# A change to a kernel

A Trainium2 kernel in raw Bass. Each change is traced through the code before it is run; then its result is given, and at the end why.

## The inputs

From the reference program:

~~~python
D_MODEL = 1024
BATCH = 1
SEQ = 512
DEPTH = 1
GRID_W = 64
CTX_LEN = 256
MIX_W = D_MODEL
NA_HEADS = 8
NA_HEAD_DIM = 64
NA_W = NA_HEADS * NA_HEAD_DIM
NA_KH = 8
NA_KW = 16
SGU_GROUPS = 8
SGU_W = MIX_W - NA_W
SGU_GROUP_DIM = SGU_W // SGU_GROUPS
SGU_CHUNK = 128
IN_COLS = 3 * NA_W + 2 * SGU_W
N_GROUPS = 4
EXPERTS_PER_GROUP = 4
N_EXPERTS = N_GROUPS * EXPERTS_PER_GROUP
TOP_K = 2
D_EXPERT = D_MODEL // 2
N_MOD = 6
EPS = 1e-6
DEPTH_2 = 2
D_MIX = D_MODEL
D_CONV = D_MIX // 4
D_LRU = D_MIX // 4
D_ATTN = D_MIX // 2
CONV_KERNEL = 31
LRU_HEADS = 4
LRU_HEAD_DIM = D_LRU // LRU_HEADS
LRU_CONV = 4
LRU_C = 8.0
HEAD_DIM = 64
N_Q_HEADS = D_ATTN // HEAD_DIM
N_KV_HEADS = 2
GQA_REP = N_Q_HEADS // N_KV_HEADS
KV_DIM = N_KV_HEADS * HEAD_DIM
WINDOW = 128
BLOCK = 128
REL_BUCKETS = 32
REL_MAX_DIST = 128
D_FF = 2816
ALPHA = (2.0 * DEPTH_2) ** 0.25
BETA = (8.0 * DEPTH_2) ** -0.25
LN_EPS = 1e-5
D_IN = 2 * D_CONV + 2 * D_LRU + D_ATTN + 2 * KV_DIM
def setup_inputs(seed=0):
    out = dict(first_inputs(seed))
    for name, value in second_inputs(seed + 1).items():
        if name != "x":
            out[name + "_2"] = value
    return out
def setup_inputs(seed=0):
    import zlib
    import numpy as np
    out = dict(_drawn_inputs(seed))
    spreads = {}
    factors = {'q_gain': 8.0,
     'k_gain': 8.0,
     'rpb': 8.0,
     'sgu_ln': 200.0,
     'sgu_b': 200.0,
     'out_gain': 16.587,
     'rg_b': 200.0,
     're_b': 200.0,
     'conv_dw_b_2': 8.0,
     'conv_ln_g_2': 3.138,
     'conv_ln_b_2': 8.0,
     'lru_conv_b_2': 3.857,
     'lru_ba_2': 64.0,
     'lru_bx_2': 31.638,
     'attn_sinks_2': 23.436,
     'rg_w': 2.889,
     're_w': 3.533,
     'w1': 2.746,
     'rel_bias_2': 2.782}
    for name, (base, spread) in spreads.items():
        noise = np.random.default_rng([zlib.crc32(name.encode()), seed]).standard_normal(out[name].shape)
        drawn = base * np.exp(spread * noise) if base else spread * noise
        out[name] = __import__('jax').numpy.asarray(drawn.astype(out[name].dtype))
    for name, factor in factors.items():
        out[name] = (out[name] * factor).astype(out[name].dtype)
    return out
~~~

## The kernel

This version passes the check below. Parts that the changes do not touch are left out, as marked.

~~~python
import concourse.bass as bass
from concourse import mybir
from contextlib import ExitStack
import numpy as np
import math
f32 = mybir.dt.float32
f32r = mybir.dt.float32r
ALU = mybir.AluOpType
ACT = mybir.ActivationFunctionType
AX = mybir.AxisListType
ds = bass.ds
P = 128
SEQ = 512
D = 1024
KC = D // P
TB = SEQ // P
# ... lines 17 to 19 left out
FC = D_FF // P
# ... lines 21 to 29 left out
CONV_K = 31
LRU_K = 4
LRU_C = 8.0
QH = 8
BAND = 2 * P
# ... lines 35 to 37 left out
DIST = 3 * P
# ... lines 39 to 42 left out
NB_ROWS = 8
GRID = 64
KW = 16
RP = 2 * GRID - 1
# ... lines 47 to 53 stand in the diff
GROUPS, EPG, EXPERTS = 4, 4, 16
D_EXP = 512
MAX_BLOCKS = 23
# ... lines 57 to 59 left out
class Tile:
    def __init__(self, at, pairs=0):
        self.at, self.pairs, self.slot = at, pairs, at % 2
    def plus(self, n):
        return self.at + n + 2 * self.pairs
    def loads(self):
        return 16 * (self.at // 2 + 1) + 16 * self.pairs
class DistanceRows:
    def __init__(self, nc, room, sem, A, PS):
        self.nc, self.A, self.PS = nc, A, PS
        self.rows = nc.dram_tensor("dist_rows", [QH, P, DIST], f32, kind="Internal").ap()
# ... lines 71 to 78 left out
    def stores(self, sp):
        sp.wait_ge(self.ready, 1)
        sp.dma_start(self.rows.rearrange("h (g r) w -> (h g) r w", g=P // QH), self.by_dist.unsqueeze(1).to_broadcast([P, QH, DIST])).then_inc(self.stored, 16)
# ... lines 82 to 95 left out
def shared(nc, ctx):
    S = Shared()
    sb = lambda n, shape, dt=f32: ctx.enter_context(nc.sbuf_tensor(n, shape, dt))
    sem = lambda n: ctx.enter_context(nc.semaphore(n))
    S.xtok = sb("xtok", [P, TB, D])
    S.xT_hi = sb("xT_hi", [P, KC, SEQ], f32r)
    S.xT_lo = sb("xT_lo", [P, KC, SEQ], f32r)
    S.raw = sb("w_raw", [P, 4, D])
    S.whi = sb("w_part_hi", [P, 2, D], f32r)
    S.wlo = sb("w_part_lo", [P, 2, D], f32r)
    S.ident = sb("identity", [P, P])
    S.PS = ctx.enter_context(nc.psum_tensor("PS", [P, 8, 512], f32))
    S.w_loaded = [sem("w_loaded0"), sem("w_loaded1")]
    S.w_hi, S.w_lo, S.w_used = sem("w_hi_ready"), sem("w_lo_ready"), sem("w_used")
    return S
def first_block(nc, ctx0, S, A, stop=None):
    xtok, xT_hi, xT_lo, raw, whi, wlo, ident, PS = S.xtok, S.xT_hi, S.xT_lo, S.raw, S.whi, S.wlo, S.ident, S.PS
    w_loaded, w_hi, w_lo, w_used = S.w_loaded, S.w_hi, S.w_lo, S.w_used
    ctx = ctx0.enter_context(ExitStack())
    own_sems = []
    def sem(n):
        own_sems.append(nc.alloc_semaphore(n))
        return own_sems[-1]
    def sb(c, n, shape, dt=f32):
        return c.enter_context(nc.sbuf_tensor(n, shape, dt))
# ... lines 121 to 124 left out
    def split_hi(t):
        nc.scalar.wait_ge(w_loaded[t.slot], t.loads())
        if t.plus(-1) > 0:
            nc.scalar.wait_ge(w_used, t.plus(-1))
        nc.scalar.activation(whi[:, t.slot, :], raw[:, t.slot, :], ACT.Copy).then_inc(w_hi, 1)
    def split_lo(t):
        nc.vector.wait_ge(w_hi, t.plus(1))
        nc.vector.tensor_tensor(wlo[:, t.slot, :], raw[:, t.slot, :], whi[:, t.slot, :].bitcast(f32), ALU.subtract).then_inc(w_lo, 1)
# ... lines 133 to 138 left out
    ga_row = sb(ctx, "ga_row", [P, D])
    modT = sb(ctx, "modT", [P, 2, KC, 2])
    eps6 = sb(ctx, "eps6", [P, 1])
# ... lines 142 to 149 stand in the diff
    s_in, s_c, s_cb, s_scb = sem("x_loaded"), sem("c_loaded"), sem("c_silu"), sem("c_bcast")
    ADA_LOADS = ((0, 4), (4, 8), (8, 12), (12, 14), (14, 16))
    s_aw = [sem(f"ada_w{k}") for k in range(len(ADA_LOADS))]
# ... lines 153 to 159 stand in the diff
    nbt = sb(under, "nb_bias", [P, 8, 3 * WIN])
    xn = nbt[:, :, :].rearrange("p h n -> p (h n)").rearrange("p (b n) -> p b n", n=D)
    ada = ExitStack()
# ... lines 163 to 169 stand in the diff
    a_whi, a_wlo = (t[:, :, :].rearrange("p k n -> p (k n)").rearrange("p (s n) -> p s n", n=D) for t in (xT_hi, xT_lo))
    w_in_cols = [0, 1, 2, 3, 4, 1, 2]
    def w_in_tile(sp, n):
        load_tile(sp, Tile(n), A["w_in"][0, n % 4 * 2 * P:(n % 4 + 1) * 2 * P, w_in_cols[n // 4] * HALF:(w_in_cols[n // 4] + 1) * HALF].rearrange("(k p) n -> p k n", p=P))
# ... lines 174 to 176 left out
    EARLY, LATE = (0, 1, 4, 5), (2, 3, 6, 7)
    rows_bank = (2, 6)
    with nc.Block() as block:
# ... lines 180 to 187 stand in the diff
                w_in_tile(sp, n)
            sp.dma_start(xn[:, TB:, :], A["ctx"][0].rearrange("(b p) d -> p b d", p=P)).then_inc(s_ctx, 16)
        @block.gpsimd
# ... lines 191 to 197 stand in the diff
            def rows_out(n):
                act.wait_ge(a_used, KC * (n + 1) - WHOLE)
                nc.scalar.activation(five_rows[0:4, n, :], PS[0:4, rows_bank[n]:rows_bank[n] + 2, :].rearrange("p a n -> p (a n)"), ACT.Copy).then_inc(s_rows, 1)
            act.dma_start(ident[:, :], A["ident"]).then_inc(s_in, 16)
            act.dma_start(cond_sum[:, :], A["cond_sum"]).then_inc(s_in, 16)
            for n in range(2):
                act.dma_start(five_rows[4:5, n, :], A["b_ada"][0:1, n * D:(n + 1) * D]).then_inc(s_brow, 16)
            act.wait_ge(s_c, 16)
# ... lines 206 to 235 stand in the diff
            def section_out(n):
                dve.wait_ge(s_wide, n + 1)
                src = PS[:, rows_bank[n], 0:2 * KC].rearrange("p (c v) -> p c v", v=2)
# ... lines 239 to 241 left out
            dve.wait_ge(s_rt, 1)
            V.reciprocal(ssum[:, 0:TB], ssum[:, 0:TB])
            dve.drain().then_inc(s_rt, 1)
            for b in range(2, TB):
                V.tensor_scalar(xn[:, b, :], xtok[:, b, :], ssum[:, b:b + 1], None, ALU.mult).then_inc(s_xn, 1)
            for q in pieces:
                p = q - WHOLE
                dve.wait_ge(a_hi, p + 1)
# ... lines 250 to 255 stand in the diff
            def turned(n):
                pe.wait_ge(s_rows, n + 1)
# ... lines 258 to 262 left out
            pe.wait_ge(s_rps, 1)
            pe.wait_ge(s_aw[0], 16)
# ... lines 265 to 275 stand in the diff
                pe.wait_ge(a_lo, p + 1)
                for part in (a_whi, a_wlo):
# ... lines 278 to 283 stand in the diff
    ada.close()
    keep = ctx.enter_context(ExitStack())
# ... lines 286 to 292 left out
    k_tok = sb(proj, "k_tok", [P, TB + CB_, HALF])
    sqb = raw[:, 2:4, :].rearrange("p a n -> p (a n)").rearrange("p (b n) -> p b n", n=HALF)
# ... lines 295 to 301 stand in the diff
    HC = (hc_hi, hc_lo)
    def chunk(i):
        kc, of_ctx = i % KC, i // KC
# ... lines 305 to 307 left out
    def modulate_act(act, i):
        src, b, s, (hi, _), full = chunk(i)
        if i not in EARLY:
            act.wait_ge(tr1, LATE.index(i) + 1 if i < KC else i // 2 * 2 + 2 - len(EARLY))
        if i % 2 == 0:
            if i >= 2:
                act.wait_ge(rd1, i - 1)
            nc.scalar.activation(full, src, ACT.Identity, bias=b, scale=s)
        nc.scalar.activation(hi, src, ACT.Identity, bias=b, scale=s).then_inc(hi1, 1)
    def modulate_dve(dve, i):
# ... lines 318 to 324 left out
        nc.vector.tensor_tensor(lo, full, hi.bitcast(f32), ALU.subtract).then_inc(rd1, 1)
    tr1, hi1, rd1, evac1 = sem("h_tr"), sem("h_hi"), sem("h_ready"), sem("proj_evac")
# ... lines 327 to 342 left out
    with nc.Block() as block:
        @block.sync
        def _(sp):
            sp.dma_start(ln_row[:, :], A["sgu_ln"][0].partition_broadcast(P)).then_inc(s_row, 16)
            sp.dma_start(qk_gain[:, :], A["qk_gainT"]).then_inc(s_row, 16)
            for s, (sec, _) in enumerate(late):
                sp.dma_start(late_bias[late_on(s), :], A["b_ada"][0:1, sec * D:(sec + 1) * D]).then_inc(s_brow, 16)
            for n in range(2, N_WIN):
                w_in_tile(sp, n)
                if n - 2 < len(LATE_AT):
                    for p in range(late_from[n - 2], late_from[n - 1]):
# ... lines 354 to 356 left out
                        sp.dma_start(late_raw[:, p % LATE_RING, :], A["w_ada"][0, kc * P:(kc + 1) * P, sec * D:(sec + 1) * D]).then_inc(s_aw[p % LATE_RING], 16)
# ... lines 358 to 362 left out
        def _(pool):
            nc.gpsimd.memset(ones_p[:, :], 1.0)
# ... lines 365 to 381 stand in the diff
            pool.wait_ge(s_vst, 16)
        @block.tensor
        def _(pe):
            for kc in LATE:
# ... lines 386 to 392 stand in the diff
                if g == 0:
                    pe.wait_ge(rd1, 2 * kp + 2)
                if n == 2:
                    pe.wait_ge(rd1, KC)
                    pe.wait_ge(s_nx, 1)
                    for kc in range(KC):
                        for b in range(CB_):
                            last = nc.tensor.transpose(PS[:, 4 + kc // 2, (kc % 2 * CB_ + b) * P:(kc % 2 * CB_ + b + 1) * P], xn[:, TB + b, kc * P:(kc + 1) * P], ident[:, :])
                        last.then_inc(tr1, 1)
                if n == 4:
                    pe.wait_ge(rd1, 2 * KC)
                pe.wait_ge(w_lo, t.plus(1))
                if kp == 0 and g >= 2:
# ... lines 406 to 414 stand in the diff
                    s = LATE_TURN[n]
                    pe.wait_ge(s_rps, 2)
                    pe.wait_ge(s_rows, 2 + s + 1)
                    pe.wait_ge(evac1, g)
                    for h in range(2):
                        last = nc.tensor.matmul(PS[:, late_banks(n).start + h, :], ones_p[:, :], late_sums[s % 2][:, h * HALF:(h + 1) * HALF], start=True, stop=True)
# ... lines 421 to 428 stand in the diff
            act.wait_ge(s_ctx, 16)
            for b in range(CB_):
                nc.scalar.activation(hc_lo[:, 4 * b:4 * b + 4, :].rearrange("p a n -> p (a n)"), xn[:, TB + b, :], ACT.Square, accum_out=ssum[:, TB + b:TB + b + 1])
            act.drain()
            nc.scalar.activation(ssum[:, TB:TB + CB_], ssum[:, TB:TB + CB_], ACT.Sqrt, bias=eps6[:, 0:1], scale=1.0 / D).then_inc(s_cr, 1)
            dst = [(q_tok[:, :, :], ACT.Copy), (k_tok[:, 0:TB, :], ACT.Copy), (v_tok[:, 0:TB, :], ACT.Copy), (ug[:, :, :], ACT.Gelu_apprx_tanh),
                   (vs[:, :, :], ACT.Gelu_apprx_tanh), (k_tok[:, TB:, :], ACT.Copy), (v_tok[:, TB:, :], ACT.Copy)]
            for g in range(7):
                for kp in range(4):
# ... lines 438 to 443 left out
                    if kp == 2 and g in (1, 2, 6):
# ... lines 445 to 447 left out
                        nc.scalar.activation(hsum[:, r, 0:w], hsum[:, r, 0:w], ACT.Sqrt, bias=eps6[:, 0:1], scale=1.0 / HD).then_inc(nr, 1)
                    if kp == 2 and g == 5:
                        act.wait_ge(lnv, 1)
                        nc.scalar.activation(ssum[:, 0:TB], ssum[:, 0:TB], ACT.Sqrt, bias=eps6[:, 0:1]).then_inc(lnv, 1)
                act.wait_ge(w_used, 4 * (g + 1))
                d, fn = dst[g]
                nb = d.shape[1]
                nc.scalar.activation(d, PS[:, 4 * (g % 2):4 * (g % 2) + nb, :], fn).then_inc(evac1, 1)
# ... lines 456 to 463 stand in the diff
            dve.wait_ge(s_cr, 1)
            V.reciprocal(ssum[:, TB:TB + CB_], ssum[:, TB:TB + CB_])
            dve.drain()
            for b in range(CB_):
                V.tensor_scalar(xn[:, TB + b, :], xn[:, TB + b, :], ssum[:, TB + b:TB + b + 1], None, ALU.mult)
# ... lines 469 to 473 left out
            def head_norm(step, src, nb, r):
# ... lines 475 to 479 left out
                if step == 1:
                    V.tensor_reduce(hsum[:, r, 0:8 * nb], q3, AX.X, ALU.add).then_inc(nv, 1)
# ... lines 482 to 487 left out
            def vs_norm(step):
# ... lines 489 to 492 left out
                if step == 1:
# ... lines 494 to 496 left out
                    V.tensor_copy(ssum[:, 0:TB], sqb[:, 1, 0:2 * TB].rearrange("p (b v) -> p b v", v=2)[:, :, 1]).then_inc(lnv, 1)
# ... lines 498 to 526 left out
            for g in range(7):
                for kp in range(4):
# ... lines 529 to 536 left out
                    if g >= 1 and kp == 0:
                        dve.wait_ge(evac1, g)
# ... lines 539 to 557 left out
    mx = sb(att, "row_max1", [P, 4, 2])
# ... lines 559 to 568 left out
    S.distance_rows = DistanceRows(nc, raw, sem, A, PS)
# ... lines 570 to 674 left out
    MERGE_ROWS = [2, 3, 0, 1]
    def w_out_tile(sp, n):
        half, kp = n // 4, MERGE_ROWS[n % 4]
        load_tile(sp, Tile(N_WIN + n), A["w_out"][0, kp * 2 * P:(kp + 1) * 2 * P, half * HALF:(half + 1) * HALF].rearrange("(k p) n -> p k n", p=P))
# ... lines 679 to 798 left out
    with nc.Block() as block:
# ... lines 800 to 888 left out
        def _(pe):
# ... lines 890 to 898 left out
            for n in range(8):
                half, kp = n // 4, MERGE_ROWS[n % 4]
# ... lines 901 to 966 left out
        near, last = [engine.value_load(plan[0:1, at:at + 1], min_val=EXPERTS - 2, max_val=MAX_BLOCKS) for at in (26, 25)]
# ... lines 968 to 984 left out
    lower = sb(rt, "before", [P, P])
# ... lines 986 to 1214 left out
    with nc.Block() as block:
        @block.sync
        def _(sp):
            def rows(j):
# ... lines 1219 to 1415 left out
    S.ys, S.slot_i, S.gates, S.y_rows = ys, slot_i, gates, raw_more
# ... lines 1417 to 1421 left out
    S.finish_first = finish
# ... lines 1423 to 1436 left out
def second_block(nc, ctx, S, A, out):
    xtok, xT_hi, xT_lo, ident, PS = S.xtok, S.xT_hi, S.xT_lo, S.ident, S.PS
    whi, wlo = S.whi, S.wlo
    def sem(n):
        return ctx.enter_context(nc.semaphore(n))
    def sb(c, n, shape, dt=f32):
        return c.enter_context(nc.sbuf_tensor(n, shape, dt))
# ... lines 1444 to 1451 left out
    def split_hi(t):
        nc.scalar.wait_ge(w_loaded[t.n % 4], t.loads)
        if t.free is not None:
            nc.scalar.wait_ge(w_used, t.free)
        nc.scalar.activation(t.hi, raw[t.n % 4], ACT.Copy).then_inc(w_hi, 1)
    def split_lo(t):
        nc.vector.wait_ge(w_hi, t.made)
        nc.vector.tensor_tensor(t.lo, raw[t.n % 4], t.hi.bitcast(f32), ALU.subtract).then_inc(w_lo, 1)
# ... lines 1460 to 1507 left out
    def down_src(l, j, n):
        half, kp = n // (FC // 2), n % (FC // 2)
# ... lines 1510 to 1514 left out
    MOUT_ORDER = [2, 3, 0, 1]
    def mout_src(l, n):
        half, kp = n // 4, MOUT_ORDER[n % 4]
# ... lines 1518 to 1577 left out
        for kc in (0, 4, 1, 5, 2, 6, 3, 7):
# ... lines 1579 to 1650 left out
    def ffn(s):
# ... lines 1652 to 1654 left out
        with ExitStack() as c:
# ... lines 1656 to 1674 left out
            with nc.Block() as block:
# ... lines 1676 to 1682 left out
                def _(sp):
# ... lines 1684 to 1692 left out
                    if final:
                        rows = out[0].rearrange("(b p) d -> p b d", p=P)
# ... lines 1695 to 1807 left out
                def _(pe):
# ... lines 1809 to 1834 left out
                    def down(n, blocks):
                        half, kp = n // (FC // 2), n % (FC // 2)
                        t = T(N_UP + n)
                        pe.wait_ge(w_lo, t.made)
                        if half == 0:
                            pe.wait_ge(f["h_ready"], q0 + 2 * kp + UP_HEAD + 2)
# ... lines 1841 to 1854 left out
                            transposes(pe, s + 1, 0)
                        down(n, (2, 3))
# ... lines 1857 to 1863 stand in the diff
        E = (N_MIN + 6) * l
        PE_TAPS, EARLY_TAPS = 6, 10
        with ExitStack() as c:
            small = sb(c, f"mix_small_l{l}", [P, 2, 48])
            sink_l = sb(c, f"sink_l_l{l}", [P, QH])
# ... lines 1869 to 1871 left out
            sig = sb(c, f"conv_gate_l{l}", [P, 2, SEQ])
# ... lines 1873 to 1876 left out
            xc = sb(c, f"lru_conv_l{l}", [P, 2, SEQ])
            r_g = sb(c, f"gate_r_l{l}", [P, 2, SEQ])
            i_g = sb(c, f"gate_i_l{l}", [P, 2, SEQ])
            th = sb(c, f"tanh_t_l{l}", [P, 2, SEQ])
            lamc = sb(c, f"lam_consts_l{l}", [P, 2, 8])
# ... lines 1882 to 1888 stand in the diff
            smax = sb(c, f"row_max_l{l}", [P, 2, TB])
            nmax = sb(c, f"neg_max_l{l}", [P, 2, TB])
            dsum = sb(c, f"row_sum_l{l}", [P, 4, TB])
            esink = sb(c, f"exp_sink_l{l}", [P, 4, TB])
# ... lines 1893 to 1913 left out
            with nc.Block() as block:
                @block.sync
                def _(sp):
                    sp.dma_start(small[:, :, 0:42], A["mix_small_2"][l]).then_inc(m["small_loaded"], 16)
                    sp.dma_start(sink_l[:, :], A["attn_sinks_2"][l, :].partition_broadcast(P)).then_inc(m["small_loaded"], 16)
                    for n in (4, 5):
                        load_tile(sp, T(n), mix_src(l, n))
                    sp.dma_start(bias_tab[:, :, :], S.distance_rows.table()).then_inc(m["table_in"], 16)
                    sp.wait_ge(m["pads_set"], l + 1)
                    for ch in range(2):
                        for hh in range(2):
                            for dst, src in ((gate_a, "lru_wa_2"), (gate_x, "lru_wx_2")):
                                sp.dma_start(dst[hh * HD:(hh + 1) * HD, ch, hh * HD:(hh + 1) * HD], A[src][l, 2 * ch + hh]).then_inc(m["gates_loaded"], 16)
# ... lines 1927 to 1940 left out
                def _(pe):
                    def unit(u):
# ... lines 1943 to 1948 left out
                        if u == 19:
                            pe.wait_ge(m["q_lo"], 5 * l + 1)
# ... lines 1951 to 1963 left out
                    last.then_inc(m["v_turned"], 1)
                    for u in range(17, N_MIN + 6):
                        unit(u)
                    pe.wait_ge(m["diags"], l + 1)
                    pe.wait_ge(m["glu_whole"], l + 1)
# ... lines 1969 to 1971 left out
                    last.then_inc(m["taps_done"], 1)
# ... lines 1973 to 2034 left out
                def _(dve):
# ... lines 2036 to 2047 left out
                    V.tensor_tensor(lamc[:, :, 0], lamc[:, :, 0], small[:, :, LAM], ALU.min).then_inc(m["chain_a"], 1)
                    def gated(half):
                        at = slice(half * CUT, (half + 1) * CUT)
                        rows = glu[:, :, CONV_K - 1 + at.start:CONV_K - 1 + at.stop]
# ... lines 2052 to 2054 left out
                    def tap(k, half=None):
                        at = slice(0, SEQ) if half is None else slice(half * CUT, (half + 1) * CUT)
                        for ch in range(2):
                            rows = glu[:, ch, at.start + k:at.stop + k]
# ... lines 2059 to 2063 left out
                    def qk_lo(n):
# ... lines 2065 to 2073 left out
                        last.then_inc(m["q_lo"], 1)
# ... lines 2075 to 2082 left out
                    dve.drain().then_inc(m["glu_whole"], 1)
# ... lines 2084 to 2086 left out
                    dve.wait_ge(m["chain_b"], 2 * l + 1)
                    V.tensor_scalar(lamc[:, :, 2], lamc[:, :, 1], 1.0, None, ALU.add)
                    dve.drain().then_inc(m["chain_a"], 1)
# ... lines 2090 to 2098 left out
                    for k in range(EARLY_TAPS, CONV_K - PE_TAPS):
                        if k in (10, 13, 16, 19, 22):
                            split_lo(T(9 + (k - 10) // 3))
                        if k == 16:
                            dve.wait_ge(m["chain_b"], 2 * l + 2)
# ... lines 2104 to 2126 left out
                    dve.wait_ge(m["taps_done"], l + 1)
# ... lines 2128 to 2134 left out
            with nc.Block() as block:
                @block.sync
                def _(sp):
                    for n in range(4):
# ... lines 2139 to 2148 stand in the diff
                        p, at = u % 2, 2 * (u % 2)
                        if u >= 2:
                            pe.wait_ge(m["scores_read"], U + u - 1)
                        for b in range(TB):
                            k0 = P if b == 0 else 0
                            out, rows, keys = PS[:, at + b // 2, b % 2 * BAND + k0:(b % 2 + 1) * BAND], slice(b * P, (b + 1) * P), slice(b * P - P + k0, (b + 1) * P)
                            nc.tensor.matmul(out, q_parts[:, u, rows], k_hi[:, p, keys], start=b % 2 == 0, stop=False, skip_group_check=True)
                            last = nc.tensor.matmul(out, q_parts[:, u, rows], k_lo[:, p, keys], start=False, stop=b % 2 == 1, skip_group_check=True)
                        last.then_inc(m["scores_done"], 1)
                    def prob_transposes(u):
                        pe.wait_ge(m["probs_out"], U + u + 1)
                        if u >= 1:
                            pe.wait_ge(m["pt_out0"], U + u)
                            pe.wait_ge(m["pt_out1"], U + u)
                        else:
                            pe.wait_ge(m["gates_out"], l + 1)
# ... lines 2165 to 2167 left out
                        last.then_inc(m["ptr_done"], 1)
                    def outputs(u):
                        pe.wait_ge(m["pt_out0"], U + u + 1)
                        pe.wait_ge(m["pt_out1"], U + u + 1)
                        if u >= 2:
                            pe.wait_ge(m["o_out"], U + u - 1)
# ... lines 2174 to 2179 left out
                        last.then_inc(m["o_done"], 1)
# ... lines 2181 to 2186 left out
                    pe.wait_ge(m["gates_out"], l + 1)
# ... lines 2188 to 2203 left out
                def _(act):
                    act.wait_ge(m["gates_done"], l + 1)
                    for ch in range(2):
                        nc.scalar.activation(r_g[:, ch, :], PS[:, 4 + 2 * ch, :], ACT.Sigmoid, bias=small[:, ch, BA:BA + 1])
                        nc.scalar.activation(i_g[:, ch, :], PS[:, 5 + 2 * ch, :], ACT.Sigmoid, bias=small[:, ch, BX:BX + 1])
# ... lines 2209 to 2220 stand in the diff
                            last.then_inc(m["probs_out"], 1)
                        if u >= 1:
                            act.wait_ge(m["ptr_done"], U + u)
# ... lines 2224 to 2236 stand in the diff
                    split_hi(TO(1))
                @block.vector
                def _(dve):
                    V = nc.vector
                    def maxima(u):
                        sc = PS[:, 2 * (u % 2):2 * (u % 2) + 2, :].rearrange("q a (b k) -> q (a b) k", k=BAND)
                        pr, mx = prob[:, u % 2], smax[:, u % 2]
# ... lines 2244 to 2257 stand in the diff
                        V.tensor_copy(pT[:, u % 2, 0, 1:, :], PS[:, 4, P:].rearrange("k (b q) -> k b q", q=P)).then_inc(m["pt_out0"], 1)
                        V.tensor_tensor(dsum[:, u % 4, :], dsum[:, u % 4, :], esink[:, u % 4, :], ALU.add)
                        dve.drain()
                        V.reciprocal(dsum[:, u % 4, :], dsum[:, u % 4, :])
                        dve.drain()
                    def normalised(u):
                        dve.wait_ge(m["o_done"], U + u + 1)
                        h = u // 2 + 4 * (u % 2)
                        V.tensor_tensor(o_tok[:, :, h * HD:(h + 1) * HD], PS[:, 6 + u % 2, :].rearrange("q (b d) -> q b d", d=P)[:, :, u % 2 * HD:(u % 2 + 1) * HD],
                                        dsum[:, u % 4, :].unsqueeze(2).to_broadcast([P, TB, HD]), ALU.mult).then_inc(m["o_out"], 1)
                    for u in range(QH + 2):
# ... lines 2269 to 2274 left out
                        if u == 0:
                            dve.wait_ge(m["mean_done"], l + 1)
                            for ch in range(2):
                                V.tensor_tensor(conv[:, ch, :], conv[:, ch, :], PS[:, 6, :], ALU.subtract)
# ... lines 2279 to 2300 stand in the diff
                    split_lo(TO(1))
            room.close()
            spare_out = spare("mix_out")
            TO = lambda n: mix_out_tile(s, n, spare_out)
            with nc.Block() as block:
# ... lines 2306 to 2311 left out
                def _(act):
                    for kc in range(4):
                        act.wait_ge(m["otr_done"], l * 4 + kc + 1)
                        nc.scalar.activation(xT_hi[:, 4 + kc, :], PS[:, kc, :], ACT.Copy).then_inc(m["y_hi"], 1)
# ... lines 2316 to 2320 left out
                    nc.scalar.activation(xT_hi[:, 0:2, :], sq[:, :, :], ACT.Copy).then_inc(m["silu_out"], 1)
# ... lines 2322 to 2330 left out
                def _(dve):
# ... lines 2332 to 2341 left out
                    nc.vector.tensor_tensor(xT_lo[:, 0:2, :], sq[:, :, :], xT_hi[:, 0:2, :].bitcast(f32), ALU.subtract).then_inc(m["conv_ready"], 1)
# ... lines 2343 to 2357 left out
                    dve.drain().then_inc(m["half0_read"], 1)
# ... lines 2359 to 2365 left out
                def _(pe):
                    for kc in range(4):
                        for b in range(TB):
                            last = nc.tensor.transpose(PS[:, kc, b * P:(b + 1) * P], o_tok[:, b, kc * P:(kc + 1) * P], ident[:, :])
                        last.then_inc(m["otr_done"], 1)
                    def out_rows(n, blocks, start, stop):
                        half, kp = n // 4, MOUT_ORDER[n % 4]
                        t = TO(n)
                        pe.wait_ge(w_lo, t.made)
                        if n < 2:
                            pe.wait_ge(m["y_ready"], l * 4 + 2 * (kp - 1))
                        if n == 2:
                            pe.wait_ge(m["conv_ready"], l + 1)
# ... lines 2379 to 2391 left out
                    pe.wait_ge(m["half0_read"], l + 1)
# ... lines 2393 to 2401 left out
def constants():
# ... lines 2403 to 2412 left out
    return {
# ... lines 2414 to 2417 left out
        "cond_sum": np.array([[1, 0], [0, 1], [1, 0], [0, 1], [1, 1]], np.float32),
        "nb_mask": np.ascontiguousarray(np.stack([np.where((kcol + f >= start) & (kcol + f < start + KW), 0, NEG) for start, f in starts], 1).astype(np.float32)),
        "distance_mask": np.ascontiguousarray(np.broadcast_to(np.where((back >= 0) & (back < P), 0, NEG).astype(np.float32), (P, DIST))),
        "bucket_hot": (bucket[None, :] == np.arange(REL_BUCKETS)[:, None]).astype(np.float32),
    }
PAIRS = [h for c in range(4) for h in (c, c + 4)]
def laid_out(inputs):
# ... lines 2425 to 2436 stand in the diff
    A["lnT_2"] = c(np.stack([g("ln_g_2"), g("ln_b_2")], 2).reshape(LAYERS, 3, 2, KC, P).transpose(0, 4, 1, 2, 3))
    w = g("w_in_2")
    wq = w[:, :, 1024:1536].reshape(LAYERS, D, QH, HD)[:, :, PAIRS].reshape(LAYERS, D, QH * HD)
    A["w_in_2"] = c(np.concatenate([w[:, :, :1024], wq, w[:, :, 1536:]], 2))
    A["rel_bias_2"] = c(g("rel_bias_2")[:, PAIRS])
    A["attn_sinks_2"] = c(g("attn_sinks_2")[:, PAIRS])
    rows = [g("conv_dw_w_2")] + [g(n)[:, None] for n in ("conv_dw_b_2", "conv_ln_g_2", "conv_ln_b_2")] + [g("lru_conv_w_2")] + [
# ... lines 2444 to 2447 left out
def build(nc, A, out):
    with ExitStack() as ctx:
        S = shared(nc, ctx)
# ... lines 2451 to 2456 left out
    arrays, A = {}, {}
    for name, a in laid_out(inputs).items():
        arrays["in_" + name] = a
        A[name] = nc.dram_tensor("in_" + name, a.shape, mybir.dt.from_np(a.dtype), kind="ExternalInput").ap()
# ... lines 2461 to 2463 left out
~~~

## The check

Each version is built for the chip and then run in the instruction-level simulator with its race detector on. The run must end, and the outputs must be finite and agree with the reference within bounds. A version can fail by a data race, a semaphore race, a deadlock, NaN or inf, wrong values, a read of memory that it has not written, or a refusal by the build. The simulator fills memory that was never written with NaN and refuses most reads of bytes that still belong to an earlier tile.

## Change 1, to the kernel above

~~~diff
--- before.py
+++ after.py
@@ -47,7 +47,6 @@
 NDR = 15
 WCOLS = 32
 QCOLS = 16
-SKEW = (NDR + 1) * RP
 WIN = NB_ROWS * WCOLS
 W_FROM = [0, 8, 24, 32]
 W_KIND = [0, 1, 1, 2]
@@ -142,8 +141,6 @@
     ssum = sb(ctx, "sum_of_squares", [P, 8])
     tmp = sb(ctx, "evac_tmp1", [P, 2, SEQ])
     out_gT = sb(ctx, "out_gainT", [P, KC])
-    rpad_rows = nc.dram_tensor("rpb_rows", [8, NDR * RP], f32, kind="Internal").ap()
-    skewed = nc.dram_tensor("rpb_skewed", [8, (P + 1) * SKEW], f32, kind="Internal").ap()
     v_rows = nc.dram_tensor("v_rows", [SEQ, HALF], f32, kind="Internal").ap()
     ys = nc.dram_tensor("expert_rows", [MAX_BLOCKS * P, D], f32, kind="Internal").ap()
     xs_rows = nc.dram_tensor("slot_rows", [(MAX_BLOCKS + 1) * P, D], f32, kind="Internal").ap()
@@ -153,7 +150,7 @@
     s_brow, s_x = sem("ada_bias_rows"), sem("x_in")
     s_cl, a_hi, a_lo, a_used = sem("c_parts"), sem("ada_hi"), sem("ada_lo"), sem("ada_used")
     s_rows, s_wide, s_out, s_xn = sem("ada_rows"), sem("ada_spread"), sem("ada_out"), sem("x_normed")
-    s_rt, s_rpb, s_rpr, s_rps = sem("ssum_root"), sem("rpb_in"), sem("rpb_rows_sem"), sem("rpb_pad")
+    s_rt, s_rps = sem("ssum_root"), sem("constants_set_first")
     s_ctx = sem("ctx_loaded")
     sc4 = sb(ctx, "silu_c", [P, KC, 4])
     under = ctx.enter_context(ExitStack())
@@ -163,7 +160,6 @@
     wada = sb(ada, "wada", [P, 2 * KC, D])
     c2 = sb(ada, "c_in", [P, KC, 2])
     c4 = sb(ada, "silu_c_parts", [P, KC, 4], f32r)
-    rpad = sb(ada, "rpb_padded", [8 * NDR, RP])
     cond_sum = sb(ada, "cond_sum", [5, 2])
     late_rows = nc.dram_tensor("late_rows", [4, D], f32, kind="Internal").ap()
     five_rows = sb(ada, "five_rows", [5, 2, D])
@@ -180,8 +176,9 @@
         @block.sync
         def _(sp):
             sp.dma_start(c2[:, :, :], A["cT"]).then_inc(s_c, 16)
-            sp.dma_start(xtok[:, :, :], A["x"][0].rearrange("(b p) d -> p b d", p=P)).then_inc(s_x, 16)
             for i, (q0, q1) in enumerate(ADA_LOADS):
+                if i == 1:
+                    sp.dma_start(xtok[:, :, :], A["x"][0].rearrange("(b p) d -> p b d", p=P)).then_inc(s_x, 16)
                 sec, k0 = q0 // KC, q0 % KC
                 sp.dma_start(wada[:, q0:q1, :], A["w_ada"][0, k0 * P:(k0 + q1 - q0) * P, sec * D:(sec + 1) * D].rearrange("(k p) n -> p k n", p=P)).then_inc(s_aw[i], 16)
             for n in range(2):
@@ -191,7 +188,6 @@
         def _(pool):
             nc.gpsimd.memset(sc4[:, :, 2:4], 0.0)
             nc.gpsimd.memset(eps6[:, :], EPS)
-            nc.gpsimd.memset(rpad[:, :], 0.0)
             pool.drain().then_inc(s_rps, 1)
         @block.scalar
         def _(act):
@@ -206,30 +202,29 @@
             nc.scalar.activation(sc4[:, :, 0:2], c2[:, :, :], ACT.Silu).then_inc(s_cb, 1)
             act.drain()
             nc.scalar.activation(c4[:, :, 0:2], sc4[:, :, 0:2], ACT.Copy).then_inc(s_cl, 1)
+            act.dma_start(out_gT[:, :], A["out_gainT"]).then_inc(s_in, 16)
             act.wait_ge(s_rps, 1)
-            act.dma_start(rpad[:, 48:79], A["rpb"][0].rearrange("h r w -> (h r) w")).then_inc(s_rpb, 16)
-            act.dma_start(out_gT[:, :], A["out_gainT"]).then_inc(s_in, 16)
             act.wait_ge(s_x, 16)
             for b in range(TB):
                 nc.scalar.activation((whi, wlo)[b // 2][:, b % 2, :], xtok[:, b, :], ACT.Square, accum_out=ssum[:, b:b + 1])
             act.drain()
             nc.scalar.activation(ssum[:, 0:TB], ssum[:, 0:TB], ACT.Sqrt, bias=eps6[:, 0:1], scale=1.0 / D).then_inc(s_rt, 1)
-            act.wait_ge(s_rpb, 16)
-            act.dma_start(rpad_rows.rearrange("h (r w) -> (h r) w", w=RP), rpad[:, :]).then_inc(s_rpr, 16)
-            act.wait_ge(s_rt, 2)
-            for b in range(2):
-                nc.scalar.activation(xn[:, b, :], xtok[:, b, :], ACT.Copy, scale=ssum[:, b:b + 1]).then_inc(s_xn, 1)
             for q in pieces:
                 p = q - WHOLE
+                if p == 2:
+                    act.wait_ge(s_rt, 2)
+                    for b in range(2):
+                        nc.scalar.activation(xn[:, b, :], xtok[:, b, :], ACT.Copy, scale=ssum[:, b:b + 1]).then_inc(s_xn, 1)
                 act.wait_ge(s_aw[load_of(q)], 16)
                 if p >= 4:
                     act.wait_ge(a_used, p - 3)
                 nc.scalar.activation(a_whi[:, p % 4, :], wada[:, q, :], ACT.Copy).then_inc(a_hi, 1)
                 if q == KC + 1:
                     rows_out(0)
+            split_hi(Tile(0))
+            split_hi(Tile(1))
             rows_out(1)
             act.wait_ge(s_in, 48)
-            act.wait_ge(s_rpr, 16)
         @block.vector
         def _(dve):
             V = nc.vector
@@ -250,6 +245,8 @@
                 V.tensor_tensor(a_wlo[:, p % 4, :], wada[:, q, :], a_whi[:, p % 4, :].bitcast(f32), ALU.subtract).then_inc(a_lo, 1)
                 if q == KC + 4:
                     section_out(0)
+            split_lo(Tile(0))
+            split_lo(Tile(1))
             section_out(1)
         @block.tensor
         def _(pe):
@@ -265,11 +262,6 @@
             for q in range(WHOLE):
                 for h in range(2):
                     nc.tensor.matmul(PS[0:4, rows_bank[0] + h, :], sc4[:, q, :], wada[:, q, h * HALF:(h + 1) * HALF], start=q == 0, stop=False, skip_group_check=True)
-            pe.wait_ge(s_xn, TB)
-            pe.wait_ge(s_in, 48)
-            for c in EARLY:
-                for b in range(TB):
-                    nc.tensor.transpose(PS[:, c, b * P:(b + 1) * P], xn[:, b, c * P:(c + 1) * P], ident[:, :])
             pe.wait_ge(s_scb, 1)
             for q in pieces:
                 n, kc, p = q // KC, q % KC, q - WHOLE
@@ -278,6 +270,12 @@
                     for h in range(2):
                         last = nc.tensor.matmul(PS[0:4, rows_bank[n] + h, :], c4[:, kc, :], part[:, p % 4, h * HALF:(h + 1) * HALF], start=q == KC and part is a_whi, stop=kc == KC - 1 and part is a_wlo, skip_group_check=True)
                 last.then_inc(a_used, 1)
+                if q == KC - 1:
+                    pe.wait_ge(s_xn, TB)
+                    pe.wait_ge(s_in, 48)
+                    for c in EARLY:
+                        for b in range(TB):
+                            nc.tensor.transpose(PS[:, c, b * P:(b + 1) * P], xn[:, b, c * P:(c + 1) * P], ident[:, :])
                 if q == KC + 3:
                     turned(0)
             turned(1)
@@ -295,7 +293,7 @@
     hsum = sb(proj, "head_sums", [P, 3, TB * 8])
     ln_row = sb(proj, "sgu_ln_row", [P, HALF])
     nbm = sb(proj, "nb_mask", [P, 3, WCOLS])
-    s_tab, s_vst, s_skew = sem("nb_table"), sem("v_stored"), sem("rows_skewed")
+    s_tab, s_vst = sem("nb_table"), sem("v_stored")
     hcT = ExitStack()
     hc_hi = sb(hcT, "hc_hi", [P, KC, CTX], f32r)
     hc_lo = sb(hcT, "hc_lo", [P, KC, CTX], f32r)
@@ -365,17 +363,11 @@
             pool.drain().then_inc(s_rps, 1)
             pool.dma_start(nbm[:, :], A["nb_mask"]).then_inc(s_tab, 16)
             pool.wait_ge(tr1, 2 * KC - len(EARLY))
-            for h in range(8):
-                each = bass.AP(rpad_rows.tensor, h * NDR * RP, [[0, NB_ROWS], [0, QCOLS], [1, NDR * RP]])
-                pool.dma_start(bass.AP(skewed.tensor, h * (P + 1) * SKEW, [[QCOLS * SKEW + RP, NB_ROWS], [SKEW + 1, QCOLS], [1, NDR * RP]]), each).then_inc(s_skew, 16)
-            pool.wait_ge(s_skew, 16 * 8)
-            for h in range(8):
-                for kind, off in enumerate((0, -8, -16)):
-                    skew = bass.AP(skewed.tensor, h * (P + 1) * SKEW + 7 * RP + GRID - 1 + off, [[SKEW, P], [RP, NB_ROWS], [1, WCOLS]])
-                    pool.dma_start(nbt[:, h, kind * WIN:(kind + 1) * WIN].rearrange("p (k c) -> p k c", c=WCOLS), skew).then_inc(s_tab, 16)
+            pool.wait_ge(evac1, 2)
+            pool.dma_start(nbt[:, :, :], A["rpb_windows"]).then_inc(s_tab, 16)
             pool.wait_ge(evac1, 3)
             pool.dma_start(v_rows.rearrange("(b p) d -> p b d", p=P), v_tok[:, 0:TB, :]).then_inc(s_vst, 16)
-            pool.wait_ge(s_tab, 16 * 25)
+            pool.wait_ge(s_tab, 32)
             for h in range(8):
                 t = nbt[:, h, :].rearrange("p (v k c) -> p v k c", v=3, c=WCOLS)
                 nc.gpsimd.tensor_tensor(t, t, nbm[:, :, :].unsqueeze(2).to_broadcast([P, 3, NB_ROWS, WCOLS]), ALU.add)
@@ -386,7 +378,6 @@
                 for b in range(TB):
                     last = nc.tensor.transpose(PS[:, kc, b * P:(b + 1) * P], xn[:, b, kc * P:(kc + 1) * P], ident[:, :])
                 last.then_inc(tr1, 1)
-            pe.wait_ge(rd1, 4)
             for n in range(N_WIN):
                 g, kp = n // 4, n % 4
                 t = Tile(n)
@@ -406,9 +397,11 @@
                     pe.wait_ge(evac1, g - 1)
                     pe.wait_ge(s_out, 2 + min(g - 2, len(late)))
                 src, nb = (XT, TB) if g < NCOL else (HC, CB_)
-                for kk in range(2):
-                    kc = 2 * kp + kk
-                    for b in range(nb):
+                for b in range(nb):
+                    if n == 0 and b >= 2:
+                        pe.wait_ge(rd1, b + 1)
+                    for kk in range(2):
+                        kc = 2 * kp + kk
                         last = product(PS[:, 4 * (g % 2) + b, :], src, (slice(None), kc, slice(b * P, (b + 1) * P)), W, (slice(None), t.slot, slice(kk * HALF, (kk + 1) * HALF)), kc == 0, kc == KC - 1)
                 last.then_inc(w_used, 1)
                 if n in LATE_TURN:
@@ -421,8 +414,6 @@
                     last.then_inc(s_wide, 1)
         @block.scalar
         def _(act):
-            split_hi(Tile(0))
-            split_hi(Tile(1))
             for i in range(KC):
                 modulate_act(act, i)
             split_hi(Tile(2))
@@ -456,8 +447,6 @@
         @block.vector
         def _(dve):
             V = nc.vector
-            split_lo(Tile(0))
-            split_lo(Tile(1))
             for i in range(KC):
                 modulate_dve(dve, i)
             split_lo(Tile(2))
@@ -1857,7 +1846,7 @@
     M = {n: sem(f"mix_{n}") for n in (
         "pads_set", "small_loaded", "gates_loaded", "gates_done", "gates_out", "scan_out",
         "mean_done", "sq_done", "var_done", "std_out", "norm_out", "silu_out", "evac", "y_hi", "y_ready", "scores_done", "max_out",
-        "probs_out", "scores_read", "ptr_done", "pt_out0", "pt_out1", "tanh_out", "table_in", "divisor", "q_lo", "v_turned", "diags", "glu_whole", "taps_done", "conv_ready", "mult_sq", "mult_out", "o_done", "o_out", "otr_done", "half0_read", "chain_a", "chain_b")}
+        "probs_out", "scores_read", "ptr_done", "pt_out0", "pt_out1", "tanh_out", "table_in", "gated_in", "q_lo", "v_turned", "diags", "glu_whole", "taps_done", "conv_ready", "mult_sq", "mult_out", "o_done", "o_out", "otr_done", "half0_read", "chain_a", "chain_b")}
     def mixer(s):
         m, l = M, s // 3
         ahead = Ahead(s + 1)
@@ -1882,7 +1871,6 @@
             bias_tab = sb(c, f"rel_bias_table_l{l}", [P, QH, BAND])
             q_parts = sb(c, f"q_parts_l{l}", [P, QH, SEQ], f32r)
             k_hi = sb(c, f"k_hi_l{l}", [P, 2, SEQ], f32r)
-            row_sink = sb(c, f"head_sink_l{l}", [P, 2])
             k_lo = sb(c, f"k_lo_l{l}", [P, 2, SEQ], f32r)
             own = [slice(0, HD), slice(HD, P)]
             vt = sb(c, f"v_attn_l{l}", [P, TB, P])
@@ -2139,10 +2127,8 @@
                         load_tile(sp, Unplaced(TO(0).n + n), mout_src(l, n))
                 @block.gpsimd
                 def _(pool):
-                    pool.wait_ge(m["tanh_out"], l + 1)
-                    nc.gpsimd.tensor_tensor(xc[:, :, :], xc[:, :, :], i_g[:, :, :], ALU.mult)
-                    pool.drain()
-                    nc.gpsimd.tensor_scalar(i_g[:, :, :], th[:, :, :], 1.0, None, ALU.add).then_inc(m["divisor"], 1)
+                    pool.wait_ge(m["gates_out"], l + 1)
+                    nc.gpsimd.tensor_tensor(xc[:, :, :], xc[:, :, :], i_g[:, :, :], ALU.mult).then_inc(m["gated_in"], 1)
                 @block.tensor
                 def _(pe):
                     def scores(u):
@@ -2209,12 +2195,13 @@
                     act.drain().then_inc(m["gates_out"], 1)
                     for ch in range(2):
                         nc.scalar.activation(th[:, ch, :], r_g[:, ch, :], ACT.Tanh, scale=lamc[:, ch, 7:8])
-                        last = nc.scalar.activation(sig[:, ch, :], r_g[:, ch, :], ACT.Exp, scale=lamc[:, ch, 6:7])
-                    last.then_inc(m["tanh_out"], 1)
+                        nc.scalar.activation(sig[:, ch, :], r_g[:, ch, :], ACT.Exp, scale=lamc[:, ch, 6:7])
+                    act.drain()
+                    nc.scalar.activation(r_g[:, :, :], sig[:, :, :], ACT.Square).then_inc(m["tanh_out"], 1)
                     for u in range(QH + 1):
                         if u < QH:
                             act.wait_ge(m["max_out"], U + u + 1)
-                            nc.scalar.activation(esink[:, u % 4, :], smax[:, u % 2, :], ACT.Exp)
+                            nc.scalar.activation(esink[:, u % 4, :], nmax[:, u % 2, :], ACT.Exp, bias=sink_l[:, u:u + 1])
                             for b in range(TB):
                                 k0 = P if b == 0 else 0
                                 last = nc.scalar.activation(prob[:, u % 2, b, k0:], prob[:, u % 2, b, k0:], ACT.Exp, bias=nmax[:, u % 2, b:b + 1], accum_out=dsum[:, u % 4, b:b + 1])
@@ -2224,13 +2211,13 @@
                             if u >= 3:
                                 act.wait_ge(m["o_done"], U + u - 2)
                             nc.scalar.activation(pT[:, (u - 1) % 2, 1, :, :], PS[:, 5, :].rearrange("k (b q) -> k b q", q=P), ACT.Copy).then_inc(m["pt_out1"], 1)
-                        if u == 3:
-                            act.wait_ge(m["mult_sq"], l + 1)
-                            nc.scalar.activation(th[:, :, :], th[:, :, :], ACT.Sqrt).then_inc(m["mult_out"], 1)
                         if u == 2:
                             act.wait_ge(m["var_done"], l + 1)
                             nc.scalar.activation(xb[:, 0, 0:SEQ], PS[:, 7, :], ACT.Sqrt, bias=eps[:, 0:1]).then_inc(m["std_out"], 1)
-                        if u == 6:
+                        if u == 2:
+                            act.wait_ge(m["mult_sq"], l + 1)
+                            nc.scalar.activation(th[:, :, :], th[:, :, :], ACT.Sqrt).then_inc(m["mult_out"], 1)
+                        if u == 5:
                             act.wait_ge(m["scan_out"], l + 1)
                             nc.scalar.activation(xT_hi[:, 2:4, :], xc[:, :, :], ACT.Copy).then_inc(m["y_hi"], 1)
                     split_hi(TO(0))
@@ -2244,14 +2231,11 @@
                         if u == 0:
                             dve.wait_ge(m["table_in"], 16 * (l + 1))
                         dve.wait_ge(m["scores_done"], U + u + 1)
-                        V.tensor_copy(row_sink[:, u % 2:u % 2 + 1], sink_l[:, u:u + 1])
                         for b in range(TB):
                             k0 = P if b == 0 else 0
                             V.tensor_tensor_reduce(pr[:, b, k0:], sc[:, b, k0:], bias_tab[:, u, k0:], 1.0, NEG, ALU.add, ALU.max, mx[:, b:b + 1])
                         dve.drain().then_inc(m["scores_read"], 1)
-                        V.tensor_scalar(nmax[:, u % 2, :], mx, row_sink[:, u % 2:u % 2 + 1], -1.0, ALU.max, ALU.mult)
-                        dve.drain()
-                        V.tensor_scalar(mx, nmax[:, u % 2, :], row_sink[:, u % 2:u % 2 + 1], None, ALU.add)
+                        V.tensor_scalar(nmax[:, u % 2, :], mx, sink_l[:, u:u + 1], -1.0, ALU.max, ALU.mult)
                         dve.drain().then_inc(m["max_out"], 1)
                     def copy_transposed(u):
                         dve.wait_ge(m["ptr_done"], U + u + 1)
@@ -2279,22 +2263,19 @@
                             dve.drain()
                             V.tensor_tensor(sq[:, :, :], conv[:, :, :], conv[:, :, :], ALU.mult).then_inc(m["sq_done"], 1)
                         elif u == 1:
-                            dve.wait_ge(m["divisor"], l + 1)
-                            V.reciprocal(i_g[:, 0, :], i_g[:, 0, :])
-                        elif u == 2:
-                            V.reciprocal(i_g[:, 1, :], i_g[:, 1, :])
-                            dve.drain()
-                            V.scalar_tensor_tensor(th[:, :, :], th[:, :, :], 2.0, i_g[:, :, :], ALU.mult, ALU.mult).then_inc(m["mult_sq"], 1)
-                        elif u == 4:
+                            dve.wait_ge(m["tanh_out"], l + 1)
+                            V.scalar_tensor_tensor(th[:, :, :], r_g[:, :, :], 1.0, th[:, :, :], ALU.add, ALU.mult).then_inc(m["mult_sq"], 1)
+                        elif u == 3:
                             dve.wait_ge(m["mult_out"], l + 1)
+                            dve.wait_ge(m["gated_in"], l + 1)
                             V.tensor_tensor(xc[:, :, :], xc[:, :, :], th[:, :, :], ALU.mult)
                             dve.drain()
                             for ch in range(2):
                                 V.tensor_tensor_scan(th[:, ch, :], sig[:, ch, :], xc[:, ch, :], 0.0, ALU.mult, ALU.add)
                             dve.drain()
-                        elif u == 5:
+                        elif u == 4:
                             V.tensor_tensor(xc[:, :, :], th[:, :, :], gb[:, :, :], ALU.mult).then_inc(m["scan_out"], 1)
-                        elif u == 7:
+                        elif u == 6:
                             dve.wait_ge(m["y_hi"], l * 5 + 1)
                             V.tensor_tensor(xT_lo[:, 2:4, :], xc[:, :, :], xT_hi[:, 2:4, :].bitcast(f32), ALU.subtract)
                     split_lo(TO(0))
@@ -2425,12 +2406,16 @@
     g = lambda n: np.asarray(inputs[n])
     c = np.ascontiguousarray
     A = {n: g(n) for n in (
-        "x", "ctx", "w_ada", "b_ada", "w_in", "rpb", "sgu_ln", "w_out", "rg_b", "re_b", "w1", "w3", "w2", "ffn_w_gate_2", "ffn_w_up_2",
+        "x", "ctx", "w_ada", "b_ada", "w_in", "sgu_ln", "w_out", "rg_b", "re_b", "w1", "w3", "w2", "ffn_w_gate_2", "ffn_w_up_2",
         "ffn_w_down_2", "ln_g_2", "ln_b_2", "lru_wa_2", "lru_wx_2", "w_out_2")}
     A["cT"] = c(np.stack([g("c")[0], g("c_ctx")], 0).reshape(2, KC, P).transpose(2, 1, 0))
     A["b_adaT"] = c(g("b_ada")[0].reshape(6, KC, P).transpose(2, 0, 1))
     A["out_gainT"] = c(g("out_gain")[0].reshape(KC, P).T)
     A["qk_gainT"] = c(np.stack([np.tile(g("q_gain")[0], 2), np.tile(g("k_gain")[0], 2)], 1))
+    rows = np.zeros((8, NDR, RP), np.float32)
+    rows[:, :, GRID - KW:GRID + KW - 1] = g("rpb")[0]
+    qr, qc, kr, kc = np.ogrid[0:NB_ROWS, 0:QCOLS, 0:NB_ROWS, 0:WCOLS]
+    A["rpb_windows"] = c(np.stack([rows[:, 7 + kr - qr, GRID - 1 + off + kc - qc].reshape(8, P, WIN) for off in (0, -8, -16)], 2).transpose(1, 0, 2, 3).reshape(P, 8, 3 * WIN))
     A["sgu_wT"] = c(g("sgu_w")[0].transpose(2, 0, 1))
     A["sgu_bT"] = c(g("sgu_b")[0].T)
     A["router_w"] = c(np.concatenate([g("rg_w")[0], g("re_w")[0].transpose(1, 0, 2).reshape(D, EXPERTS)], 1).reshape(KC, P, GROUPS + EXPERTS).transpose(1, 0, 2))
~~~

### Trace

1. The diff, in its order.
 - Constants and DRAM: `SKEW`, `rpb_rows`, `rpb_skewed`, `rpad`, `s_rpb`, `s_rpr` and `s_skew` go; `s_rps` keeps its role.
 - SP, first Block: the `xtok` load moves behind the first `wada` load.
 - ACT, first Block: `out_gT` is issued earlier, the `xn` rows 0 and 1 move to p == 2, and `split_hi` of Tiles 0 and 1 moves in; DVE gets the `split_lo` pair.
 - PE, first Block: the EARLY transposes (banks 0, 1, 4, 5) move to q == 7.
 - Second Block: the table comes in one DMA, `s_tab` 400 becomes 32, `rd1` 4 is replaced by waits per b, and the product loops swap.
 - Mixer: `divisor` becomes `gated_in`, the multiplier has a new formula, `row_sink` goes, and steps move one u earlier.
 - Host: `rpb_windows`.

2. Host table against the skewed one. The old write for (qr, qc) started at qr*(16*SKEW+RP) + qc*(SKEW+1). The old read was at (16qr+qc)*SKEW + 7RP + 63 + off + kr*RP + kc. The difference is (7+kr-qr)*RP + 63+off+kc-qc, which is exactly the new index. Rows run 0..14 and columns 32..94, inside 15 and 127. The fill 48:79 is 31 wide, as before. Indexing gives (8,8,16,8,32), reshaped to (8,128,256), stacked to (8,128,3,256), and turned to (128,8,768). `nbt` is [P, 8, 768]. Shapes and values agree.

3. When may the DMA overwrite `nbt`, an alias of `xn`? `tr1` reaches 12 after 4 LATE and 8 context increments, all of them after PE's reads of `xn`. The ACT and DVE accesses of the context rows precede `s_nx`, which PE waits for before those transposes. The extra `evac1` 2 needs only g = 0 and 1, and the old pool stream needed `evac1` 3 anyway, so no new cycle arises. `s_tab` gets 16 from `nbm` and 16 from the table, and 32 is awaited before the add.

4. First Block, ACT against DVE. Is there a cycle at p == 2? `ADA_LOADS` gives 0..4 for the first load, and `rows_out(0)` at q == 9 awaits 8 - WHOLE, consistent with WHOLE = 4. ACT sends p = 0 and 1, then awaits `s_rt` 2. DVE reaches that after `s_rt` 1 (ACT's Sqrt, already issued), before its own pieces. It closes. PE at q == 7 is p == 3: `s_xn` gets 2 from DVE and 2 from ACT before ACT's p = 2 conversion. At p = 4 ACT awaits `a_used` 1, already supplied. At p = 7 it awaits 4, which comes before the transposes in PE's stream; those need nothing later from ACT. `s_in` 48 comes from three DMAs, all issued ahead of the pieces.

5. PSUM for the moved transposes: they write banks 0, 1, 4 and 5, while the row sums use 2, 3 and later 6, 7. The Trainium skill (PSUM — Partial Sum Buffer) says a first matmul clears bits only in its own bank and quadrants, so the sums are untouched. The group in bank 2 has also had its last piece by then. `turned(0)`, which uses `cond_sum`, comes at q == 11, after the `s_in` wait.

6. Moved splits. `Tile(0)` and `Tile(1)` have `plus(-1)` of -1 and 0, so no `w_used` wait. `loads()` is 16 on each semaphore, and SP loads both tiles in this Block. `whi` and `wlo` were ACT's Square scratch. ACT drains after the squares, and DVE's write of `wlo` follows `w_hi`, which ACT increments later. Counts stay at 1 and 2 and PE's first `w_lo` wait is 1. `load_tile` itself is left out; its calls are unchanged.

7. Is removing `rd1` 4 a bank race? In g = 0 the product of block b writes bank b, and chunk i sits in bank i. At n = 0 the `rd1` wait is 2*0+2 = 2: chunks 0 and 1 are read and made, covering banks 0 and 1 and both operands kc = 0, 1. For b = 2 the wait is 3, for b = 3 it is 4, so banks 2 and 3 have been read before being written. ACT's read of a chunk precedes `hi1`, and the `rd1` increment sits on the subtraction that reads ACT's `hi`. At n = 1 the wait is 4, and g = 1 (banks 4..7) begins after `rd1` 16. The race does not occur.

8. Swapped loops: each b owns a bank, and within it kc still goes 0, 1, ..., 7 with start at 0 and stop at 7. `last` is b = nb-1, kk = 1, the final matmul; matmuls complete in program order by the skill's TensorE page. The last trip g = 6 uses nb = 2 and the same order.

9. Multiplier formula. Old: 2t/(1+t) with t = tanh(x), which is 1 - e^(-2x). New: (a²+1)*t with a = e^(-x), also 1 - e^(-2x). `sig` holds a, the decay factor of the scan. Squaring into `r_g` comes after `act.drain()`, so the Tanh and Exp have read `r_g` and `sig` is complete. `tanh_out` now sits on the Square, and DVE waits on it before reading `r_g` and `th`. No reciprocal or new singularity appears.

10. Pool now starts at `gates_out`, after ACT's drain behind both sigmoids, and ACT had awaited `gates_done`. `xc` and `i_g` are therefore complete and PE's gate products are past. DVE awaits `gated_in` l+1 before touching `xc`; one increment per layer.

11. Does moving `mult_out` to u == 2 and its wait to u == 3 deadlock? DVE issues `mult_sq` at u == 1, and the wait directly ahead of it, `tanh_out`, is met by ACT's pre-loop work. ACT at u == 2 needs `var_done`, as before, then `mult_sq`. DVE at u == 3 has passed `maxima(3)` if the left-out calls keep the obvious order; those lines and PE's schedule are unchanged. ACT's u == 2 tail needs nothing from DVE's u == 3 tail. `scan_out` at DVE u == 4 meets ACT u == 5, and `y_hi` meets DVE u == 6. Both run forward: ACT u == 5 needs `max_out` of u = 5, which DVE gives before its u == 6. `y_hi` is still the first of five per layer.

12. Sinks. Now nmax = -max(mx, sink) and `esink` = exp(nmax + sink), the same as the old exp of `mx` after the addition. Both the pointer scalar and the bias are [P, 1] SBUF operands, and `sink_l` was loaded in the previous Block. The drain on `scores_read` precedes the read of `mx`, and another on `max_out` precedes ACT's read. Could `nmax` be overwritten at u+2 while ACT reads? `esink` precedes the probability exps on ACT, which already read that same slot until `probs_out`; the lifetime is not extended.

13. Space only shrinks in SBUF. Forecast: the version should finish with matching values. The riskiest new access is PE's write to banks 2 and 3 at n = 0 without the full wait; `pe.wait_ge(rd1, b + 1)` closes it. The remaining doubt lies in the left-out loop orders of the mixer.

Verdict before the run: it passes the check (chance of passing: 90 in 100).

### Result

The version passed the check. It also gave the right result on a Trainium2 chip.

## Why change 1 passed

A near version failed with a data race:

~~~text
RaceCondition: Single-core race (core 0)
READ(eps6) without proper synchronization with prior op WRITE(eps6) which is Pool instruction #6, but this READ is only synchronized with Pool instructions through #4.
Prior Instruction I-65 :  PL Memset out=[dt.float32@eps6_set:[[1, 128], [1, 1]]] mode=Const constant=897988541 
Current Instruction I-84 : ACT Activation out=[dt.float32@sum_of_squares_set:[[8, 128], [1, 4]]] in=[dt.float32@sum_of_squares_set:[[8, 128], [1, 4]], dt.float32@eps6_set:[[1, 128], [1, 1]], 0.0009765625, 0] func=ActivationFunctionType.Sqrt  update:S[ssum_root]++1
~~~

From that version to this one:

~~~diff
--- before.py
+++ after.py
@@ -204,4 +204,5 @@
             nc.scalar.activation(c4[:, :, 0:2], sc4[:, :, 0:2], ACT.Copy).then_inc(s_cl, 1)
             act.dma_start(out_gT[:, :], A["out_gainT"]).then_inc(s_in, 16)
+            act.wait_ge(s_rps, 1)
             act.wait_ge(s_x, 16)
             for b in range(TB):
~~~

The easiest place to break is the bias of the first Sqrt on ACT: `nc.scalar.activation(ssum[:, 0:TB], ssum[:, 0:TB], ACT.Sqrt, bias=eps6[:, 0:1], scale=1.0 / D)`. Pool writes those bytes with `nc.gpsimd.memset(eps6[:, :], EPS)` and announces it with `pool.drain().then_inc(s_rps, 1)`.

Before the change, `act.wait_ge(s_rps, 1)` stood directly ahead of the DMA into `rpad`, so it looked like that DMA's guard. The change removes `rpad`, its memset and its DMA but keeps the wait, which still orders the memset of `eps6` before the Sqrt.

The near version differs by that one line. Its message names exactly the pair: the Pool Memset of `eps6` (I-65, Pool instruction #6) and the ACT Sqrt that reads it (I-84), synchronized with Pool only through #4. The other waits that stay printed ahead of the Sqrt, such as `act.wait_ge(s_x, 16)`, do not wait for Pool's memset, and ACT's own `act.drain()` orders ACT's work only.

The rule comes from the message and agrees with the Trainium skill's overview page: engines run in parallel and meet only through semaphores. The near version on a chip: not run.

The trace in hindsight. The steps reach the right outcome but pass over the sharpest risk. Step 1 says "`s_rps` keeps its role", and no later step asks who reads Pool's memsets on ACT once `rpad` is gone; `eps6` is never named. Steps 2, 3, 6, 7, 9 and 10 close the table, bank, split and multiplier risks. Recounted: `tr1` 2*8-4 = 12, `rd1` 2, 3 and 4 at n = 0, `a_used` 8-4 = 4 if WHOLE is 4.

Step 4 rests on WHOLE, step 9 on the relation of the two `lamc` columns, and steps 11 and 12 on the order of the mixer's calls, all in left-out lines. The passed check settles these doubts for the simulator, and the chip result agrees.

To carry over. When a change removes a buffer's memset and the DMA that followed a wait, list every other buffer written before the same semaphore's increment, and check that each reader after that wait is still ordered behind its write.
